# A change to a kernel

A Trainium2 kernel in raw Bass. Each change is traced through the code before it is run; then its result is given, and at the end why.

## The inputs

From the reference program:

~~~python
D_MODEL = 2048
BATCH = 1
SEQ = 256
DEPTH = 2
CHUNK = 64
Q_BLOCK = 128
N_A = DEPTH // 2
N_B = DEPTH - N_A
PLE_DIM = 256
RMS_EPS = 1e-6
NEG_INF = -1e30
SB_HEAD_DIM = 128
SB_HEADS = D_MODEL // SB_HEAD_DIM
SB_WIDTH = SB_HEADS * SB_HEAD_DIM
QK_NOPE_DIM = 128
QK_ROPE_DIM = 64
V_HEAD_DIM = 128
MLA_HEADS = D_MODEL // V_HEAD_DIM
Q_LORA_RANK = D_MODEL // 4
KV_LORA_RANK = D_MODEL // 4
MLA_WIDTH = MLA_HEADS * V_HEAD_DIM
QK_HEAD_DIM = QK_NOPE_DIM + QK_ROPE_DIM
ROPE_THETA = 10000.0
DEPTH_2 = 1
N_META = 16
MIX_WIDTH = D_MODEL
GLA_WIDTH = MIX_WIDTH // 2
POOL_WIDTH = MIX_WIDTH - GLA_WIDTH
GLA_HEADS = 4
GLA_DV = GLA_WIDTH // GLA_HEADS
GLA_DK = GLA_DV // 2
GLA_KW = GLA_HEADS * GLA_DK
GATE_RANK = 16
GATE_TAU = 16.0
POOL_WINDOWS = (2, 4, 8, 16)
POOL_GROUPS = len(POOL_WINDOWS)
POOL_GC = POOL_WIDTH // POOL_GROUPS
D_FF = 4 * D_MODEL
EPS = 1e-6
D_IN = 2 * GLA_KW + 2 * GLA_WIDTH + GATE_RANK + POOL_WIDTH
_drawn_inputs = setup_inputs
def setup_inputs(seed=0):
    out = dict(first_inputs(seed))
    for name, value in second_inputs(seed + 1).items():
        if name != "x":
            out[name + "_2"] = value
    return out
def setup_inputs(seed=0):
    import zlib
    import numpy as np
    out = dict(_drawn_inputs(seed))
    spreads = {}
    factors = {'norm1_w_2': 5.315,
     'gate_b_2': 6.104,
     'gla_norm_w_2': 8.0,
     'norm2_w_2': 14.298,
     'final_norm_w_2': 7.708,
     'pool_scale_2': 3.217}
    for name, (base, spread) in spreads.items():
        noise = np.random.default_rng([zlib.crc32(name.encode()), seed]).standard_normal(out[name].shape)
        drawn = base * np.exp(spread * noise) if base else spread * noise
        out[name] = __import__('jax').numpy.asarray(drawn.astype(out[name].dtype))
    for name, factor in factors.items():
        out[name] = (out[name] * factor).astype(out[name].dtype)
    return out
~~~

## The kernel

This version passes the check below. Parts that the changes do not touch are left out, as marked.

~~~python
from contextlib import ExitStack
import numpy as np
import concourse.bass as bass
from concourse import mybir
F32 = mybir.dt.float32
F32R = mybir.dt.float32r
ALU = mybir.AluOpType
ACT = mybir.ActivationFunctionType
AX = mybir.AxisListType.X
P = 128
SEQ = 256
TT = SEQ // P
D = 2048
KT = D // P
CH = 512
NCH = D // CH
QT = CH // P
EPS = 1e-6
NEG = -1e30
HEADS = 16
HD = 128
ROPE = 64
LORA = 512
LK = LORA // P
QHEAD = HD + ROPE
CHUNK = 64
META = 16
GLA_H = 4
DK = 128
DV = 256
GKW = GLA_H * DK
GRANK = 16
TAU = 16.0
WINDOWS = (2, 4, 8, 16)
PGC = 256
DFF = 4 * D
# ... lines 37 to 45 stand in the diff
LEN = SEQ + META
LPAD = 2 * META + SEQ
RING = 4
FIRST = {1: [2, 3], 2: [4], 3: [5], 4: [6], 5: [7]}
class Stage:
    def __init__(self, name, weight, chunks, units, kt, cols):
        self.name, self.weight, self.chunks, self.units, self.kt, self.cols = name, weight, chunks, units, kt, cols
        self.u0 = self.c0 = 0
def plan():
    deep = KT // 2
    st = [
        Stage("qk", "w_in_a", 8, deep, 2, CH), Stage("v", "w_in_a", 4, deep, 2, CH),
        Stage("g", "w_in_a", 4, deep, 2, CH), Stage("out_a", "w_out_a", 4, deep, 2, CH),
        Stage("ple0", "w_ple_proj", 4, 1, 2, CH), Stage("gate0", "w_ple_gate", 4, deep, 2, CH),
        Stage("ckv", "w_dkv", 2, deep, 2, KVC),
        Stage("cq", "w_in_b", 1, deep, 2, CH), Stage("uk", "w_uk", 8, 1, 4, 2 * HD), Stage("uv", "w_uv", 2, 2, 2, CH),
        Stage("uq", "w_uq", 1, 2, 2, 2 * QHEAD), Stage("uv2", "w_uv", 2, 2, 2, CH), Stage("attb", None, 11, 46, 2, CH),
        Stage("out_b", "w_out_b", 4, deep, 2, CH), Stage("ple1", "w_ple_proj", 4, 1, 2, CH),
        Stage("gate1", "w_ple_gate", 4, deep, 2, CH),
        Stage("q2", "w_in_2", 1, deep, 2, CH), Stage("k2", "w_in_2", 2, 4, 4, PGC), Stage("v2", "w_in_2", 4, 4, 4, PGC),
        Stage("pu", "w_in_2", 4, 4, 4, PGC), Stage("r2", "w_in_2", 2, deep, 2, CH),
        Stage("pool", "pool_w_2", 2, 1, 4, PGC), Stage("out2", "w_out_2", 4, deep, 2, CH),
# ... lines 68 to 72 left out
        s.u0, s.c0 = u, c
# ... lines 74 to 76 left out
def join(*hooks):
    return {u: [f for h in hooks for f in h.get(u, [])] for u in sorted({u for h in hooks for u in h})}
# ... lines 79 to 106 left out
def build(nc, w, const, out):
    S, units = plan()
    table, where = constants()
    ctx = ExitStack()
    with ctx:
# ... lines 112 to 119 left out
        KB = 1024
# ... lines 121 to 136 left out
        bhi = sb("bhi", [P, KT, SEQ], F32R, r1)
        blo = sb("blo", [P, KT, SEQ], F32R, r1 + 16 * KB)
# ... lines 139 to 146 left out
        gcol = sb("gcol", [P, P], F32, region(512))
# ... lines 148 to 157 left out
        mov = sb("mov", [P, TT, P // BLK, QT, BLK], F32, mov_at)
# ... lines 159 to 224 left out
        warm = sb("warm", [P, 2], F32, st_at + 896)
        acc = [[ctx.enter_context(nc.psum_tensor(f"acc{p}{t}", [P, CH], F32)) for t in range(TT)] for p in range(2)]
        tp = [ctx.enter_context(nc.psum_tensor(f"tp{p}", [P, CH], F32)) for p in range(2)]
        xb = [ctx.enter_context(nc.psum_tensor(f"xb{p}", [P, CH], F32)) for p in range(2)]
        def const_of(name, rows=P):
            a, n = where[name]
            return tab[0:rows, a:a + n]
        ident = const_of("ident")
        zeros = mov[:, 0, 0].rearrange("p f b -> p (f b)")
        GC = {"pre0": 0, "pre1": 16, "kv": 32, "norm1": 48, "norm2": 64, "kvl": 80, "ql": 84, "gla": 88, "pool": 90}
        RS = {"pre0": 0, "post": 1, "pre1": 2, "kvl": 3, "ql": 4, "norm1": 5, "norm2": 0, "final": 1, "norm2_sq": 3}
        sems = {}
        def sem(name):
            if name not in sems:
                sems[name] = ctx.enter_context(nc.semaphore(name))
            return sems[name]
        raw_full = [sem(f"raw_full{i}") for i in range(RING)]
        hi_done, lo_done = sem("hi_done"), sem("lo_done")
        unit_used = sem("unit_used")
        evac_act, evac_dve = sem("evac_act"), sem("evac_dve")
# ... lines 245 to 251 stand in the diff
        whole = ("gcol", "norms", "kr", "rsb", "qdec", "kend", "vT", "kvM")
        BATCH, n_all, n_split = {}, 0, 0
        for name, fs in order:
            for f in range(fs) if isinstance(fs, int) else fs:
                BATCH[name, f] = (n_all, n_split)
                n_all += 1
                n_split += 0 if name in whole else 1
        def shape_of(u):
            s = max((s for s in S.values() if s.u0 <= u), key=lambda s: s.u0)
            if s.name == "attb":
                c, k = (u - s.u0) // 6, (u - s.u0) % 6
                return s.kt, 2 * QHEAD if slot_units(c)[k][0] else CH
            return s.kt, s.cols
        def query_parts(slot):
            from_ = raw[:, slot, 0:4 * QHEAD].rearrange("p (k i c) -> p k i c", k=2, i=2)
            to = [a[:, slot, 0:4 * QHEAD].rearrange("p (k c) -> p k c", k=2) for a in (whi, wlo)]
            for part, at in ((slice(0, HD), slice(0, 2 * HD)), (slice(HD, QHEAD), slice(2 * HD, 2 * QHEAD))):
                yield (from_[:, :, :, part], *(a[:, :, at].rearrange("p k (i c) -> p k i c", i=2) for a in to))
        def norm_at(u):
            for name, key in (("ckv", "kv"), ("cq", "pre1")):
# ... lines 272 to 310 left out
        def _(sp):
# ... lines 312 to 355 left out
            for name in ("ple0", "gate0", "ckv", "cq", "uk", "uv", "uq", "uv2"):
# ... lines 357 to 384 left out
            sp.wait_ge(x_done, 16)
# ... lines 386 to 392 left out
            stage("out2")
# ... lines 394 to 403 left out
        def _(pe):
# ... lines 405 to 419 left out
            def operands(name, uu):
                if name == "mixed" and uu >= 4:
                    pe.wait_ge(sem("pool_split"), uu - 3)
                elif (name, uu // 2) in MOVED:
                    pe.wait_ge(sem("split_lo"), MOVED.index((name, uu // 2)) + 1)
# ... lines 425 to 453 left out
            def ready(name, f):
                j = f // 2
                if name == "x0":
                    pe.wait_ge(sem("x_first_in" if f == 0 else f"x_in{j}"), 16)
                elif name in X_DONE:
                    pe.wait_ge(x_done, X_DONE[name] + j + 1)
                elif name == "mixed":
                    evacuated(S["r2"].c0 + j)
                elif name == "x5":
                    pe.wait_ge(evac_dve, S["out2"].c0 + j + 1)
                else:
                    evacuated(S["g"].c0 + j if name == "ogA" else gate_chunk_at(j))
# ... lines 466 to 478 left out
            X_DONE = {"x1": 0, "x2": 4, "x3": 8, "x4": 12}
# ... lines 480 to 492 left out
            turn("x0", 0)
            fill(9)
            turn("x0", 1)
# ... lines 496 to 535 left out
            columns_of(0, need="x0", hooks=join(turns("x0", FIRST), {6 + l: [lambda l=l: turn_p(l)] for l in range(2)}))
# ... lines 537 to 550 left out
            def logits(c):
                if c == 0:
                    pe.wait_ge(sem("tab_in"), 16)
                    pe.wait_ge(tp_done, b[0])
                    pe.wait_ge(sem("qk_scaled"), 8)
# ... lines 556 to 595 left out
            def attention_of(n):
                return {uu: [lambda m=8 * n + uu: attention_part(m)] for uu in range(8)}
            for j in range(1, 4):
                product(S["v"], j, mhi, mlo, hooks=attention_of(j - 1))
            for j in range(4):
                hooks = attention_of(3 + j)
                if j == 3:
                    hooks = join(hooks, {6: [lambda: pe.wait_ge(sem("attA_o"), HEADS // 2)]}, turns("ogA", OG_EARLY))
# ... lines 604 to 607 left out
            def post(layer, y, x1, x2):
# ... lines 609 to 611 left out
                for j in range(4):
                    product(S[f"out_{ab}"], j, bhi, blo, need=y if j == 0 else None, free=gates_out if layer and j == 0 else None, hooks=turns(y, OG_LATE[y]) if j == 0 else {})
                for j in range(4):
                    product(S[f"ple{layer}"], j, phi[:, layer], plo[:, layer])
                    if j % 2:
                        for f in (j - 1, j):
                            turn(x1, f)
                for j in range(4):
                    hooks = {} if j else turns(x1, X1_LATE)
                    if layer and j == 3:
                        hooks = join(hooks, {6: [turn_meta]})
                    product(S[f"gate{layer}"], j, *((ahi, alo) if layer else (bhi, blo)), need=x1 if j == 0 else None, hooks=hooks)
            post(0, "ogA", "x1", "x2")
            product(S["ckv"], 0, ahi, alo, need="x2", hooks=turns("x2", LAST))
            product(S["ckv"], 1, ahi, alo)
            c = S["ckv"].c0
# ... lines 628 to 632 left out
            product(S["cq"], 0, ahi, alo, hooks=join({4: [kv_scaled]}, turns_staged("ckv", {5: [0, 1]}, c + 1, c), {7: [turn_k_rope]}))
            pe.wait_ge(tp_done, BATCH["ckv", 1][0] + 1)
# ... lines 635 to 702 left out
            for c in range(SLOTS):
                more = c + 1 < SLOTS
                for k, (query, uu) in enumerate(slot_units(c)):
# ... lines 706 to 711 left out
                    if not more and k == 2:
                        for f in range(2):
                            turn("ogB", f)
# ... lines 715 to 728 left out
            post(1, "ogB", "x3", "x4")
# ... lines 730 to 740 left out
            def latents():
                pe.wait_ge(tp_done, BATCH["x4", 7][0] + 1)
# ... lines 743 to 814 left out
            product(S["q2"], 0, x4hi, x4lo, need="x4", hooks=join(turns("x4", LAST), {7: [turn_rs]}))
# ... lines 816 to 861 left out
            product(S["r2"], 1, x4hi, x4lo, hooks=join({6: [heads_out]}, turns("mixed", MIXED_EARLY)))
# ... lines 863 to 885 left out
            for j in range(4):
                product(S["out2"], j, ahi, alo, need=None if j else "mixed", hooks={})
            def up(q, j):
# ... lines 889 to 892 left out
                elif j == 0:
                    evacuated(S["out2"].c0 + 2)
                elif j == 1:
                    pe.wait_ge(tp_done, b[0])
                    pe.wait_ge(sem("norm_ssum"), NORMS.index("norm2") + 1)
# ... lines 898 to 900 left out
                    else:
                        evacuated(S["out2"].c0 + 3)
                else:
                    pe.wait_ge(sem("up_z"), 4 * (n - 1))
                for uu in range(s.units):
                    if first_x:
                        for f in LAST.get(uu, []):
                            turn("x5", f)
                        operands("x5", uu)
# ... lines 910 to 958 left out
        def _(act):
            ptr = [0]
            def split_to(target, r=0):
                for u in range(ptr[0], target):
# ... lines 963 to 974 left out
                    else:
                        for k in range(kt):
                            c = slice(k * cols, (k + 1) * cols)
                            m = act.activation(whi[:, u % RING, c], raw[:, u % RING, c], ACT.Copy, scale=gcol[:, g + k:g + k + 1])
                        m.then_inc(hi_done, 1)
                ptr[0] = max(ptr[0], target)
            def along(s, j, hooks={}, r=0):
                for uu in range(s.units):
                    split_to(min(s.u0 + j * s.units + uu + 4, units), r)
                    for hook in hooks.get(uu, []):
                        hook()
            def his(name, dst, gain, plan):
                return {uu: [lambda f=f: hi_batch(name, f, dst, gain) for f in fs] for uu, fs in plan.items()}
            def hi_mixed(f):
# ... lines 989 to 991 left out
                for i in range(2):
                    g = GC["gla"] + i
                    m = act.activation(ahi[:, 2 * f + i, :], src[:, i, :], ACT.Copy, scale=gcol[:, g:g + 1])
# ... lines 995 to 999 left out
            def hi_batch(name, f, dst, gain=None, at=None):
# ... lines 1001 to 1005 left out
                else:
                    for i in range(2):
                        m = act.activation(dst[:, 2 * k + i, :], src[:, i, :], ACT.Copy, scale=gcol[:, gain + 2 * k + i:gain + 2 * k + i + 1])
                m.then_inc(tp_hi, 1)
            def bands_moved(name, c, q, par):
                if q == 0:
                    act.wait_ge(sem("flipped"), FLIPPED.index((name, c)) + 1)
                    if MOVED.index((name, c)):
                        act.wait_ge(sem("split_lo"), MOVED.index((name, c)))
                blocks = stg[:, par].rearrange("p t (f j b) -> p t f j b", f=QT, j=P // BLK)
                for i in range(P // BLK):
                    m = act.activation(mov[q * BLK:(q + 1) * BLK, :, i], blocks[i * BLK:(i + 1) * BLK, :, :, q, :], ACT.Copy)
                m.then_inc(sem("moved"), 1)
            def hi_moved(name, c, dst, gain=None):
                act.wait_ge(sem("moved"), P // BLK * (MOVED.index((name, c)) + 1))
                src = mov[:, :].rearrange("p t i f b -> p f (t i) b")
                to = dst[:, QT * c:QT * (c + 1), :].rearrange("p f (i b) -> p f i b", b=BLK)
                if gain is None:
                    m = act.activation(to, src, ACT.Copy)
                else:
                    for k in range(QT):
                        g = gain + QT * c + k
                        m = act.activation(to[:, k], src[:, k], ACT.Copy, scale=gcol[:, g:g + 1])
                m.then_inc(sem("split_hi"), 1)
# ... lines 1030 to 1038 left out
            def sqrt_of(norm, n=TT, width=D):
                act.wait_ge(sem("norm_ssum"), NORMS.index(norm) + 1)
# ... lines 1041 to 1047 left out
            for f in range(3):
                hi_batch("x0", f, mhi, GC["pre0"])
# ... lines 1050 to 1058 left out
            for uu in range(1, s.units):
                if uu < 6:
                    hi_batch("x0", uu + 2, mhi, GC["pre0"])
# ... lines 1062 to 1071 left out
            def qk_chunk(q, i=None):
                r = 0 if i is None else i * (2 * s.units)
                along(s, q, r=r)
# ... lines 1075 to 1109 left out
            def attention_of(n):
                def part(m):
                    c, r = m // 6, m % 6
                    if r == 1 and c < HEADS // 2:
                        if c:
                            act.wait_ge(sem("attA_lo"), c)
                        softplus_abs(c)
                    if r == 2 and 1 <= c <= HEADS // 2:
                        weights(c - 1)
                    if r == 2 and c < HEADS // 2:
                        softplus_exp(c)
                    if r == 3 and c < HEADS // 2:
                        softplus_log(c)
                    if r == 4 and c < HEADS // 2:
                        softplus_hi(c)
                return {uu: [lambda m=8 * n + uu: part(m)] for uu in range(8)}
# ... lines 1126 to 1130 left out
            for j in range(4):
                along(s, j, attention_of(j - 1) if j else {})
# ... lines 1133 to 1139 left out
            for j in range(4):
                along(s, j, join(attention_of(3 + j), his("ogA", bhi, None, OG_EARLY) if j == 3 else {}))
                ended(s, j)
                if j >= 2:
                    act.wait_ge(evac_dve, s.c0 + j - 1)
                silu_out(acc[(s.c0 + j) % 2], (s.c0 + j) % 2, "pre0")
            def meta_in():
                act.wait_ge(sem("meta_in"), 16)
                for i in range(4):
                    n = sq[0]
                    sq[0] += 1
                    act.wait_ge(sem("squares"), n - 1)
                    act.activation(xb[n % 2][0:META, 0:CH], metax[0:META, i * CH:(i + 1) * CH], ACT.Square,
                                   accum_out=ssqM[0:META, i:i + 1]).then_inc(sem("squares"), 1)
                act.wait_ge(sem("meta_scaled"), 1)
                act.activation(lhi[:, :, 0:META], scaledM[:, :, :], ACT.Copy).then_inc(tp_hi, 1)
                act.wait_ge(sem("latents_in"), 32)
                act.activation(gwT[:, :, 0:GRANK], graw[:, :, :], ACT.Copy).then_inc(sem("latents_hi"), 1)
            def meta_root():
                act.wait_ge(sem("metan_ssum"), 1)
                act.activation(rootM[0:META, :], ssumM[0:META, :], ACT.Sqrt, scale=1.0 / D, bias=eps[0:META, 0:1]).then_inc(sem("metan_root"), 1)
            def og_hi(y):
                hooks = {}
                if (y, 2) in MOVED:
                    hooks = join(hooks, {1: [lambda: hi_moved(y, 2, bhi)]})
                if (y, 3) in FLIPPED:
                    hooks = join(hooks, {1 + 2 * q: [lambda q=q: bands_moved(y, 3, q, 1)] for q in range(2)}, {4: [lambda: hi_moved(y, 3, bhi)]})
                return hooks
            def post(layer, y, x1, x2, gain, norms):
                s = S[f"out_{'ab'[layer]}"]
                for j in range(4):
                    p = (s.c0 + j) % 2
                    along(s, j, join(his(y, bhi, None, OG_LATE[y]), og_hi(y)) if j == 0 else {})
                    ended(s, j)
                    act.wait_ge(sem("squares"), sq[0])
                    if j:
                        act.wait_ge(evac_act, s.c0 + j)
                    act.activation(xb[0][:, 0:CH], acc[p][0][:, :], ACT.Square, accum_out=ssq[:, 0, j:j + 1]).then_inc(sem("post_squared"), 1)
                    act.wait_ge(sem("post_gained"), 4 * layer + j + 1)
                    act.activation(xb[1][:, 0:CH], acc[p][1][:, :], ACT.Square, accum_out=ssq[:, 1, j:j + 1]).then_inc(evac_act, 1)
                    if j == 2:
                        act.activation(root[:, TT:TT + 1], eps_col, ACT.Sqrt).then_inc(sem("sqrt_ready"), 1)
                act.wait_ge(sem("sqrt_ready"), layer + 1)
                act.wait_ge(evac_act, s.c0 + 4)
                sqrt_of(f"post{layer}")
                s = S[f"ple{layer}"]
                for j in range(4):
                    p = (s.c0 + j) % 2
                    split_to(s.u0 + j + 4)
                    if j % 2:
                        for f in (j - 1, j):
                            hi_batch(x1, f, ahi if layer else bhi)
# ... lines 1192 to 1196 left out
                for j in range(4):
                    c, p = s.c0 + j, (s.c0 + j) % 2
                    def last_squares(j=j):
                        act.wait_ge(x_done, 8 * layer + 4 + j)
                        squares(norms, j - 1, x)
                    hooks = join({4: [last_squares]}, {6: [lambda j=j: hi_moved(x2, j - 1, x4hi if layer else ahi, gain)]}) if j else join(his(x1, ahi if layer else bhi, None, X1_LATE), {q: [lambda q=q: bands_moved(x1, 3, q, 1)] for q in range(2)},
                                                                    {3: [lambda: hi_moved(x1, 3, ahi if layer else bhi)]})
                    along(s, j, join(hooks, {6: [meta_in], 7: [meta_root]}) if layer and j == 3 else hooks)
# ... lines 1205 to 1208 left out
            def x_norm(layer, norms, junk=None):
                act.wait_ge(x_done, 8 * layer + 8)
                squares(norms, 3, x, junk)
                sqrt_of(norms)
            post(0, "ogA", "x1", "x2", None, "pre1")
# ... lines 1214 to 1218 left out
            s = S["ckv"]
            p = s.c0 % 2
            along(s, 0, join(his("x2", ahi, None, LAST), {5: [lambda: x_norm(0, "pre1")]}))
# ... lines 1222 to 1224 left out
            along(s, 1)
# ... lines 1226 to 1233 left out
            along(s, 0, his("ckv", kvhi, GC["kvl"], {5: [0, 1]}))
# ... lines 1235 to 1238 left out
            for j in range(s.chunks):
# ... lines 1240 to 1243 left out
                along(s, j)
# ... lines 1245 to 1247 left out
            def values_out(name, j, at, hooks={}):
                s = S[name]
                along(s, j, hooks)
# ... lines 1251 to 1276 left out
            along(S["uq"], 0)
# ... lines 1278 to 1282 left out
            for c in range(SLOTS):
                for query, uu in slot_units(c):
# ... lines 1285 to 1292 left out
                    if c == SLOTS - 1 and uu % 4 == 2:
                        for f in range(2):
                            hi_batch("ogB", f, bhi)
# ... lines 1296 to 1311 left out
            post(1, "ogB", "x3", "x4", GC["norm1"], "norm1")
# ... lines 1313 to 1316 left out
            along(s, 0, join(his("x4", x4hi, GC["norm1"], LAST), {5: [queries_norm]}))
# ... lines 1318 to 1349 left out
            def columns(name, j, dst, hooks={}):
                s = S[name]
                along(s, j, hooks)
# ... lines 1353 to 1380 left out
            for j in range(2):
                p = (s.c0 + j) % 2
                along(s, j, join({0: [lambda: hi_pooled(3)]}, his_mixed(MIXED_EARLY)) if j else
# ... lines 1384 to 1389 left out
            for j in range(2):
                c = s.c0 + j
                split_to(s.u0 + j + 1 + 3)
                for g in range(2):
# ... lines 1394 to 1397 left out
                    for i in range(2):
                        n = GC["pool"] + 4 * j + 2 * g + i
                        m = act.activation(zP[j][:, 2 * g + i, :], pool_bank(j, g)[i][:, SEQ:], ACT.Copy, scale=gcol[:, n:n + 1])
# ... lines 1401 to 1415 left out
            s = S["out2"]
            for j in range(4):
# ... lines 1418 to 1420 left out
                along(s, j, join({4: [last_squares]}, {6: [lambda j=j: hi_moved("x5", j - 1, x5hi, GC["norm2"])]}) if j else {2 * i + g: [lambda i=i, g=g: hi_pool(i, g)] for i in range(2) for g in range(2)})
                added(s, j)
            def x5_norm():
                act.wait_ge(evac_dve, S["out2"].c0 + 4)
                squares("norm2", 3, x, acc[(S["out2"].c0 + 3) % 2][0])
# ... lines 1426 to 1432 left out
            for q in range(DFF // D):
                s = S[f"up{q}"]
                for j in range(4):
                    if j:
                        hooks = up_his(4 * q + j - 1)
                    else:
                        hooks = {} if q else join(his("x5", x5hi, GC["norm2"], LAST), {4: [x5_norm]})
# ... lines 1440 to 1442 left out
                    along(s, j, hooks)
# ... lines 1444 to 1453 left out
                for j in range(4):
                    along(s, j, {} if j else up_his(4 * q + 3))
# ... lines 1456 to 1472 left out
        def _(dve):
            ptr = [0]
            def split_to(target, r=0):
                for u in range(ptr[0], target):
# ... lines 1477 to 1487 left out
                    else:
                        for k in range(kt):
                            c = slice(k * cols, (k + 1) * cols)
                            m = dve.scalar_tensor_tensor(out=wlo[:, u % RING, c], in0=raw[:, u % RING, c], scalar=gcol[:, g + k:g + k + 1],
# ... lines 1492 to 1494 left out
            def along(s, j, hooks={}, r=0, ahead={}):
                for uu in range(s.units):
                    for hook in ahead.get(uu, []):
                        hook()
                    split_to(min(s.u0 + j * s.units + uu + 4, units), r)
                    for hook in hooks.get(uu, []):
                        hook()
            def los(name, hi, lo, gain, plan):
                return {uu: [lambda f=f: lo_batch(name, f, hi, lo, gain) for f in fs] for uu, fs in plan.items()}
            def copies(name, dst, plan):
                return {uu: [lambda f=f: copy_batch(name, f, dst[:, 2 * f:2 * f + 2, :]) for f in fs] for uu, fs in plan.items()}
            def ended(s, j, r=0):
                dve.wait_ge(unit_used, s.u0 + (j + 1) * s.units + r)
            def bank(n):
                return tp[n % 2][:, :].rearrange("p (i t) -> p i t", i=2)
            def lo_batch(name, f, hi, lo, gain=None):
                n, k = BATCH[name, f]
                dve.wait_ge(tp_hi, k + 1)
                tiles = slice(2 * f, 2 * f + 2)
                if gain is None:
                    m = dve.tensor_tensor(lo[:, tiles, :], bank(n), hi[:, tiles, :].bitcast(F32), ALU.subtract)
                else:
                    for i in range(2):
                        g = gain(f, i) if callable(gain) else gain + 2 * f + i
                        m = dve.scalar_tensor_tensor(out=lo[:, 2 * f + i, :], in0=bank(n)[:, i, :], scalar=gcol[:, g:g + 1],
                                                     in1=hi[:, 2 * f + i, :].bitcast(F32), op0=ALU.mult, op1=ALU.subtract)
                m.then_inc(tp_done, 1)
            def flipped(src, c, par):
                for t in range(TT):
                    m = dve.transpose(stg[:, par, t, :], src[:, t, c * CH:(c + 1) * CH])
                m.then_inc(sem("flipped"), 1)
# ... lines 1526 to 1532 stand in the diff
                m.then_inc(sem("moved"), 1)
            def moves(name, c):
                return {1 + q: [lambda q=q: blocks_turned(name, c, q)] for q in range(P // BLK)}
            def lo_moved(name, c, hi, lo, gain=None):
                dve.wait_ge(sem("split_hi"), MOVED.index((name, c)) + 1)
                src = mov[:, :].rearrange("p t i f b -> p f (t i) b")
                from_hi, to = (a[:, QT * c:QT * (c + 1), :].rearrange("p f (i b) -> p f i b", b=BLK) for a in (hi, lo))
                if gain is None:
                    m = dve.tensor_tensor(to, src, from_hi.bitcast(F32), ALU.subtract)
                else:
                    for k in range(QT):
                        g = gain + QT * c + k
                        m = dve.scalar_tensor_tensor(out=to[:, k], in0=src[:, k], scalar=gcol[:, g:g + 1], in1=from_hi[:, k].bitcast(F32),
                                                     op0=ALU.mult, op1=ALU.subtract)
                m.then_inc(sem("split_lo"), 1)
            def copy_batch(name, f, dst, r=0):
                n = BATCH[name, f][0]
                dve.wait_ge(tp_full, n + 1 + r)
                dve.tensor_copy(dst, bank(n)).then_inc(tp_done, 1)
            def scaled(dst, src, norm, t):
# ... lines 1553 to 1556 left out
            def inverse_root(norm):
                dve.wait_ge(sem("norm_root"), NORMS.index(norm) + 1)
# ... lines 1559 to 1566 left out
            def norms_out(name, a, b_):
                n = BATCH[name, 0][0]
                dve.wait_ge(tp_full, n + 1)
                dve.tensor_copy(gcol[:, a:b_], tp[n % 2][:, a:b_]).then_inc(tp_done, 1)
            norms_out("gcol", 0, 16)
            dve.wait_ge(tp_done, 1)
            for f in range(3):
                lo_batch("x0", f, mhi, mlo, GC["pre0"])
# ... lines 1575 to 1582 left out
            for uu in range(1, s.units):
                if uu < 6:
                    lo_batch("x0", uu + 2, mhi, mlo, GC["pre0"])
                else:
                    n, k = BATCH["p", uu - 6]
                    dve.wait_ge(tp_hi, k + 1)
                    dve.tensor_tensor(plo[:, uu - 6], bank(n), phi[:, uu - 6].bitcast(F32), ALU.subtract).then_inc(tp_done, 1)
                split_to(s.u0 + uu + 3)
            norm_of("pre0")
            dve.wait_ge(sem("pre0_rs"), 1)
            s = S["qk"]
            tiles = [[acc[0][0], acc[0][1], acc[1][0], acc[1][1]], [xb[0], xb[1], tp[0], tp[1]]]
            dve.wait_ge(sem("ident_in"), 16)
            for t in range(TT):
                m = scaled(diagA[:, t, :], ident, "pre0", t)
            m.then_inc(sem("pre0_diag"), 1)
            def qk_scaled(q, i=None):
                dve.wait_ge(evac_dve, q + 1 if i is None else q + 1 + i * 2)
                at = QT * q if i is None else QT * q + i * 8
                dve.tensor_tensor(qkT[:, bass.ds(at, QT), :], qkT[:, bass.ds(at, QT), :], rsA[:, None, :].to_broadcast((P, QT, SEQ)),
                                  ALU.mult).then_inc(sem("qk_scaled"), 1)
            def rs_row_out():
                dve.wait_ge(sem("rsA_full"), 1)
                dve.tensor_copy(rsA[:, :], acc[0][0][:, 0:SEQ]).then_inc(sem("rsA_out"), 1)
                dve.wait_ge(sem("rsA_out"), 1)
# ... lines 1608 to 1614 stand in the diff
                    at = QT * q + ct if i is None else QT * q + ct + i * 8
                    row = qkT[:, bass.ds(at, 1), :]
                    m = dve.tensor_tensor(row, row, tiles[q % 2][ct][:, 0:SEQ].rearrange("p (o t) -> p o t", o=1), ALU.add)
                m.then_inc(evac_dve, 1)
            qk_chunk(0)
            qk_chunk(1)
            with dve.Fori(0, 3) as i:
                first = ptr[0]
                for q in (2, 3):
                    qk_chunk(q, i)
            ptr[0] = first + 3 * 2 * s.units
            def scores_out_a(c):
                dve.wait_ge(sem("attA_logits"), c + 1)
                dve.wait_ge(sem("tab_in"), 16)
                if c >= 2:
                    dve.wait_ge(sem("attA_out"), c - 1)
                for i in range(2):
                    dve.scalar_tensor_tensor(out=zA[:, c % 2, i, :], in0=xb[i][:, 0:3 * P], scalar=HD ** -0.5, in1=const_of("strict_neg"),
                                             op0=ALU.mult, op1=ALU.add).then_inc(sem("attA_z"), 1)
            def softplus(c):
                dve.wait_ge(sem("attA_t"), 3 * (c + 1))
# ... lines 1636 to 1650 left out
            def attention_of(n):
                def part(m):
                    c, r = m // 6, m % 6
                    if r == 0 and 2 <= c <= HEADS // 2:
                        outputs_out(c - 2)
                    if r == 0 and c < HEADS // 2:
                        scores_out_a(c)
                    if r == 2 and 1 <= c <= HEADS // 2:
                        less_sums(c - 1)
                    if r == 4 and c < HEADS // 2:
                        softplus_lo(c)
                    if r == 4 and c == HEADS // 2:
                        outputs_out(c - 1)
                return {uu: [lambda m=8 * n + uu: part(m)] for uu in range(8)}
            def softplus_of(n):
                return {uu: [lambda c=(8 * n + uu) // 6: softplus(c)] for uu in range(8) if (8 * n + uu) % 6 == 4 and (8 * n + uu) // 6 < HEADS // 2}
            s = S["v"]
            for j in range(4):
                along(s, j, ahead=softplus_of(j - 1) if j else {}, hooks=attention_of(j - 1) if j else {2: [lambda: qk_scaled(7)], 6: [lambda: norms_out("norms", 16, 98)]})
                ended(s, j)
                scaled(vA[:, 1, j * CH:(j + 1) * CH], acc[(s.c0 + j) % 2][1][:, :], "pre0", 1).then_inc(evac_dve, 1)
            def gated(c, p, j, outputs_done, n):
                dve.wait_ge(evac_act, c + 1)
                dve.wait_ge(outputs_done, n)
                cols = slice(j * CH, (j + 1) * CH)
# ... lines 1676 to 1682 stand in the diff
            rsM = rs[0:META, 7, 0:1]
            def meta_in():
                n, k = BATCH["meta", 0]
                dve.wait_ge(tp_full, n + 1)
                dve.tensor_tensor(scaledM[:, :, :], tp[n % 2][:, 0:KT * META].rearrange("p (k m) -> p k m", m=META),
                                  gcol[:, GC["norm1"]:GC["norm1"] + KT][:, :, None].to_broadcast((P, KT, META)), ALU.mult).then_inc(sem("meta_scaled"), 1)
                dve.wait_ge(tp_hi, k + 1)
                dve.tensor_tensor(llo[:, :, 0:META], scaledM[:, :, :], lhi[:, :, 0:META].bitcast(F32), ALU.subtract).then_inc(tp_done, 1)
                dve.wait_ge(sem("latents_hi"), 1)
                dve.tensor_tensor(gwT[:, :, GRANK:], graw[:, :, :], gwT[:, :, 0:GRANK].bitcast(F32), ALU.subtract).then_inc(sem("latents_lo"), 1)
                sq[0] += 4
                dve.wait_ge(sem("squares"), sq[0] + 6)
                dve.tensor_reduce(ssumM[0:META, :], ssqM[0:META, :], AX, ALU.add).then_inc(sem("metan_ssum"), 1)
            def meta_rs():
                dve.wait_ge(sem("metan_root"), 1)
                dve.reciprocal(rsM, rootM[0:META, :]).then_inc(sem("metan_rs"), 1)
            def og_lo(y):
                hooks = {}
                if (y, 2) in MOVED:
                    hooks = join(hooks, {1: [lambda: lo_moved(y, 2, bhi, blo)]})
                if (y, 3) in FLIPPED:
                    hooks = join(hooks, {2 * q - 3: [lambda q=q: blocks_turned(y, 3, q)] for q in (2, 3)}, {4: [lambda: lo_moved(y, 3, bhi, blo)]})
                return hooks
            def post(layer, y, x1, x2, gain, norms):
                s = S[f"out_{'ab'[layer]}"]
                for j in range(4):
                    p = (s.c0 + j) % 2
                    along(s, j, join(los(y, bhi, blo, None, OG_LATE[y]), og_lo(y)) if j == 0 else {})
                    ended(s, j)
                    if j == 0:
                        dve.wait_ge(sem(f"post_in{layer}"), 16)
                    cols = slice(j * CH, (j + 1) * CH)
                    dve.tensor_tensor(nat[:, 1, cols], acc[p][1][:, :], gains[:, cols], ALU.mult).then_inc(sem("post_gained"), 1)
                    dve.wait_ge(sem("post_squared"), 4 * layer + j + 1)
                    dve.tensor_tensor(nat[:, 0, cols], acc[p][0][:, :], gains[:, cols], ALU.mult).then_inc(evac_dve, 1)
                dve.wait_ge(evac_act, s.c0 + 4)
                dve.tensor_reduce(ssum[:, 0:TT], ssq[:, :, 0:4], AX, ALU.add).then_inc(sem("norm_ssum"), 1)
                inverse_root(f"post{layer}")
                dve.wait_ge(evac_dve, s.c0 + 4)
                dve.wait_ge(sem(f"post{layer}_rs"), 1)
                s = S[f"ple{layer}"]
                for j in range(4):
                    cols = slice(j * CH, (j + 1) * CH)
                    for t, done in enumerate((evac_dve, x_done)):
                        dve.scalar_tensor_tensor(out=x[:, t, cols], in0=nat[:, t, cols], scalar=rs[:, RS["post"], t:t + 1],
                                                 in1=x[:, t, cols], op0=ALU.mult, op1=ALU.add).then_inc(done, 1)
                    if j % 2:
                        for f in (j - 1, j):
                            lo_batch(x1, f, *((ahi, alo) if layer else (bhi, blo)))
                    split_to(s.u0 + j + 4)
                dve.wait_ge(x_done, 8 * layer + 4)
                flipped(x, 3, 1)
                s = S[f"gate{layer}"]
                for j in range(4):
                    c, p = s.c0 + j, (s.c0 + j) % 2
                    hooks = join(moves(x2, j - 1), {6: [lambda j=j: lo_moved(x2, j - 1, x4hi if layer else ahi, x4lo if layer else alo, gain)]}) if j else join(los(x1, ahi if layer else bhi, alo if layer else blo, None, X1_LATE),
                                                                    {q - 1: [lambda q=q: blocks_turned(x1, 3, q)] for q in (2, 3)},
                                                                    {3: [lambda: lo_moved(x1, 3, ahi if layer else bhi, alo if layer else blo)]})
                    along(s, j, join(hooks, {6: [meta_in], 7: [meta_rs]}) if layer and j == 3 else hooks)
# ... lines 1742 to 1745 left out
                    dve.tensor_tensor(x[:, :, cols], x[:, :, cols], pp[:, :, cols], ALU.add).then_inc(x_done, 1)
            post(0, "ogA", "x1", "x2", None, "pre1")
            s = S["ckv"]
            p = s.c0 % 2
            along(s, 0, join(los("x2", ahi, alo, None, LAST), {5: [lambda: norm_of("pre1")]}))
# ... lines 1751 to 1753 left out
            along(s, 1)
# ... lines 1755 to 1765 left out
            n = BATCH["kr", 0][0]
# ... lines 1767 to 1782 left out
            def roped_keys():
                dve.wait_ge(sem("tab_in"), 16)
                dve.wait_ge(evac_act, S["ckv"].c0 + 2)
                dve.wait_ge(evac_dve, S["ckv"].c0 + 2)
# ... lines 1787 to 1796 left out
            along(s, 0, join(los("ckv", kvhi, kvlo, GC["kvl"], {5: [0, 1]}), {2: [roped_keys], 7: [k_rope_out]}))
# ... lines 1798 to 1803 left out
            for j in range(s.chunks):
# ... lines 1805 to 1810 left out
                along(s, j)
# ... lines 1812 to 1814 left out
            def values_out(name, j, at, hooks={}):
                s = S[name]
                along(s, j, hooks)
# ... lines 1818 to 1859 left out
            along(S["uq"], 0)
# ... lines 1861 to 1866 left out
            for c in range(SLOTS):
                more = c + 1 < SLOTS
                scores_out(c)
                for k, (query, uu) in enumerate(slot_units(c)):
# ... lines 1871 to 1879 left out
                    if not more and k == 2:
                        for f in range(2):
                            lo_batch("ogB", f, bhi, blo)
# ... lines 1883 to 1887 left out
            post(1, "ogB", "x3", "x4", GC["norm1"], "norm1")
# ... lines 1889 to 1900 left out
            along(s, 0, join(los("x4", x4hi, x4lo, GC["norm1"], LAST), {5: [queries_norm], 7: [rs_out]}))
# ... lines 1902 to 1916 left out
            def columns(name, j, first, second, done, hooks={}):
                s = S[name]
                c = s.c0 + j
                along(s, j, hooks)
# ... lines 1921 to 2025 left out
            along(S["r2"], 0, {0: [lambda: pooled(0)], 2: [lambda: lo_pooled(0), lambda: pooled(1)],
                               4: [lambda: lo_pooled(1), lambda: pooled(2)], 6: [lambda: lo_pooled(2), lambda: pooled(3)]})
            along(S["r2"], 1, join({0: [lambda: lo_pooled(3)], 1: [lambda: heads_gated(0)]},
                                   los("mixed", ahi, alo, mixed_gain, MIXED_EARLY)))
            heads_gated(1)
            s = S["pool"]
            for j in range(2):
                c = s.c0 + j
                for g in range(2):
# ... lines 2035 to 2038 left out
                    for i in range(2):
                        n, z = GC["pool"] + 4 * j + 2 * g + i, zP[j][:, 2 * g + i, :]
                        m = dve.scalar_tensor_tensor(out=z, in0=pool_bank(j, g)[i][:, 0:SEQ], scalar=gcol[:, n:n + 1], in1=z,
# ... lines 2042 to 2052 left out
            def added(s, j):
# ... lines 2054 to 2056 left out
                x0, x1 = (x[:, t, j * CH:(j + 1) * CH] for t in range(TT))
                dve.tensor_tensor(x0, x0, stg[:, p, 0, :], ALU.add)
                dve.tensor_tensor(x1, x1, acc[p][1][:, :], ALU.add).then_inc(evac_dve, 1)
            for j in range(4):
                along(S["out2"], j, join(moves("x5", j - 1), {6: [lambda j=j: lo_moved("x5", j - 1, x5hi, x5lo, GC["norm2"])]}) if j else
                      {2 * i + g: [lambda i=i, g=g: lo_pool(i, g)] for i in range(2) for g in range(2)})
                added(S["out2"], j)
# ... lines 2064 to 2075 left out
            for q in range(DFF // D):
                s = S[f"up{q}"]
                for j in range(4):
# ... lines 2079 to 2081 left out
                    else:
                        hooks = {} if q else join(los("x5", x5hi, x5lo, GC["norm2"], LAST), {4: [norm2_squared]})
                    along(s, j, hooks)
# ... lines 2085 to 2092 left out
                for j in range(4 if q < DFF // D - 1 else 3):
                    along(s, j, {} if j else up_los(4 * q + 3))
# ... lines 2095 to 2106 left out
            along(s, 3)
# ... lines 2108 to 2129 left out
        def _(pool):
# ... lines 2131 to 2135 left out
            pool.wait_ge(x_done, 16)
# ... lines 2137 to 2163 left out
~~~

## The check

Each version is built for the chip and then run in the instruction-level simulator with its race detector on. The run must end, and the outputs must be finite and agree with the reference within bounds. A version can fail by a data race, a semaphore race, a deadlock, NaN or inf, wrong values, a read of memory that it has not written, or a refusal by the build. The simulator fills memory that was never written with NaN and refuses most reads of bytes that still belong to an earlier tile. The race detector takes semaphore waits and drains, with what follows from them, as order. Queue order serves between TensorE's matmuls and transposes, except in the row-tile case below; on another engine it does not order a compute instruction's write after an earlier compute instruction's read, whatever the distance. It also counts as data races, when nothing orders them, two engines on one PSUM bank and 32-partition quadrant, reads included; two matmuls from different row tiles of one tiling mode into one bank and quadrant; and two Pool instructions in which different Q7 cores both read or both write the same 16 partitions, the cores being counted from each operand's start partition. A wait on an engine's compute instruction covers its earlier compute instructions. Most reads of SBUF or PSUM bytes last written under another tensor's name are refused, padding included.

## Change 1, to the kernel above

~~~diff
--- before.py
+++ after.py
@@ -37,9 +37,9 @@
 LAST = {4: [6, 7]}
 BLK = 32
 FLIPPED = [("ogA", 3), ("x1", 3), ("ogB", 3), ("x3", 3)]
-MOVED = [(name, c) for name, cs in (("ogA", [3]), ("x1", [3]), ("x2", [0, 1, 2]), ("ogB", [3]), ("x3", [3]), ("x4", [0, 1, 2]), ("x5", [0, 1, 2])) for c in cs]
+MOVED = [(name, c) for name, cs in (("ogA", [2, 3]), ("x1", [3]), ("x2", [0, 1, 2]), ("ogB", [3]), ("x3", [3]), ("x4", [0, 1, 2]), ("x5", [0, 1, 2])) for c in cs]
 X1_LATE = {1: [4, 5]}
-OG_EARLY, OG_LATE = {6: [0, 1]}, {"ogA": {0: [2, 3], 2: [4, 5]}, "ogB": {0: [2, 3], 2: [4, 5]}}
+OG_EARLY, OG_LATE = {6: [0, 1]}, {"ogA": {0: [2, 3]}, "ogB": {0: [2, 3], 2: [4, 5]}}
 MIXED_EARLY = {7: [0, 1]}
 UNIT = 1024
 KVC = (LORA + ROPE) // 2
@@ -245,7 +245,7 @@
         tp_full, tp_hi, tp_done = sem("tp_full"), sem("tp_hi"), sem("tp_done")
         x_done = sem("x_done")
         NORMS = ("pre0", "post0", "pre1", "kvl", "ql", "post1", "norm1", "norm2")
-        order = [("gcol", 1), ("x0", 8), ("p", 2), ("norms", 1), ("ogA", [0, 1, 2, 3, 4, 5]), ("x1", 6), ("x2", [6, 7]), ("ckv", 2), ("kr", 1),
+        order = [("gcol", 1), ("x0", 8), ("p", 2), ("norms", 1), ("ogA", [0, 1, 2, 3]), ("x1", 6), ("x2", [6, 7]), ("ckv", 2), ("kr", 1),
                  ("cq", 2), ("ogB", [0, 1, 2, 3, 4, 5]), ("x3", 6), ("meta", 1),
                  ("x4", [6, 7]), ("rsb", 1), ("qdec", 2), ("kend", 2),
                  ("vT", 4), ("kvM", 1), ("mixed", 4), ("x5", [6, 7])]
@@ -1526,7 +1526,7 @@
             def blocks_turned(name, c, q):
                 src = nat if name.startswith("og") else x
                 if q == 0:
-                    dve.wait_ge(x_done if name != "x5" else evac_dve, {"x2": 5, "x4": 13, "x5": S["out2"].c0 + 1}[name] + c)
+                    dve.wait_ge(x_done if name in ("x2", "x4") else evac_dve, {"ogA": S["g"].c0 + 1, "x2": 5, "x4": 13, "x5": S["out2"].c0 + 1}[name] + c)
                 for i in range(P // BLK):
                     m = dve.transpose(mov[q * BLK:(q + 1) * BLK, :, i],
                                       src[i * BLK:(i + 1) * BLK, :, c * CH:(c + 1) * CH].rearrange("p t (f j b) -> p t f j b", f=QT, j=P // BLK)[:, :, :, q, :])
@@ -1608,7 +1608,7 @@
                 qk_scaled(0)
             def qk_chunk(q, i=None):
                 r = 0 if i is None else i * (2 * s.units)
-                along(s, q, {7: [rs_row_out]} if q == 1 else {3: [lambda: qk_scaled(q - 1, i)]} if q else {}, r)
+                along(s, q, {6: [rs_row_out]} if q == 1 else {3: [lambda: qk_scaled(q - 1, i)]} if q else {}, r)
                 for ct in range(QT):
                     n = QT * q + ct + 1
                     dve.wait_ge(sem("qk_lo_out"), n if i is None else n + i * 8)
@@ -1676,7 +1676,8 @@
                 dve.tensor_tensor(nat[:, :, cols], nat[:, :, cols], stg[:, p, :, :], ALU.mult).then_inc(evac_dve, 1)
             s = S["g"]
             for j in range(4):
-                along(s, j, ahead=softplus_of(3 + j), hooks=join(attention_of(3 + j), los("ogA", bhi, blo, None, OG_EARLY) if j == 3 else {}))
+                along(s, j, ahead=softplus_of(3 + j), hooks=join(attention_of(3 + j), join(los("ogA", bhi, blo, None, OG_EARLY),
+                                                                             {2 * q + 1: [lambda q=q: blocks_turned("ogA", 2, q)] for q in range(P // BLK)}) if j == 3 else {}))
                 gated(s.c0 + j, (s.c0 + j) % 2, j, sem("attA_o"), 2 * (j + 1))
             dve.wait_ge(evac_dve, s.c0 + 4)
             flipped(nat, 3, 1)
~~~

### Trace

1. The hunks in order.
- H1: `MOVED` gains `("ogA", 2)` at index 0, so every later index rises by 1. `OG_LATE["ogA"]` loses `2: [4, 5]`. This touches `mov`, `moved`, `split_hi`, `split_lo`, `bhi`, `blo`.
- H2: `order` drops ogA batches 4 and 5. Later `BATCH` numbers fall by 2. This touches `tp_full`, `tp_hi`, `tp_done`, `tp[n % 2]`.
- H3: `blocks_turned` accepts "ogA" and waits on `evac_dve >= S["g"].c0 + 1 + c` at q = 0.
- H4: `rs_row_out` moves from unit 7 to unit 6 of qk chunk 1. It reads `acc[0][0]`, writes `rsA`, and uses `rsA_full` and `rsA_out`.
- H5: DVE runs `blocks_turned("ogA", 2, q)` at units 1, 3, 5, 7 of g chunk 3. It reads `nat[:, :, 1024:1536]` and writes `mov`.

2. H2, batch numbers. ogA starts at n = 1 + 8 + 2 + 1 = 12. x1 started at 18 and now starts at 16, so bank parity is unchanged. PE `turns`, ACT `his` and DVE `los` all take `OG_EARLY` {0, 1} and `OG_LATE` {2, 3}: four batches, matching `order`. The printed waits use `BATCH[...]`, so they follow the new numbers. Batches 4 and 5 covered k-tiles 8 to 11, which equals `QT * 2 : QT * 3` in `hi_moved(y, 2, bhi)`. Coverage of `bhi` and `blo` stays complete.

3. H1, the `moved` count. `hi_moved` waits for `4 * (index + 1)`.
- (ogA, 2): four increments from H5 give 4, and the wait is 4.
- (ogA, 3): two from ACT `bands_moved` (units 1 and 3) and two from DVE (q = 2 at unit 1, q = 3 at unit 3) give 8, and the wait is 8.
- x1 chunk 3 then waits for 12.

Can the wait for 4 be met by another mix of increments? ACT's increments come after `hi_moved(y, 2)` in its own stream, and `bands_moved` q = 0 also waits `split_lo >= 1`. DVE's q = 2 increment follows `lo_moved(y, 2)`, which waits `split_hi >= 1`, since `join` keeps the first dictionary's hook first. Only DVE's four increments can reach 4.

4. H3, the read of `nat`. Chunk starts are qk 0, v 8, g 12, so `S["g"].c0 = 12` and the wait is 12 + 1 + 2 = 15. `gated` for j = 2 (c = 14) makes the 15th `evac_dve` increment, consistent with the passing `wait_ge(evac_dve, s.c0 + 4)` = 16 after j = 3. It stands earlier in DVE's stream than g chunk 3, so the wait is satisfiable and orders the reads after the write of columns 1024:1536. `outputs_out(7)` runs at m = 52 (unit 4), and `gated` j = 3 needs `attA_o >= 8` for columns 1536:2048, outside the range read. The body of `outputs_out` is left out.

5. H5, the transpose as an instruction. Each one reads `nat[i*32:(i+1)*32]` and writes `mov[q*32:(q+1)*32, :, i]` in 32-wide blocks. It has one SBUF input and an SBUF output, and the Trainium skill ("VectorE: DVE Perf Modes") gives DVE transposes as 32×32 blocks into SBUF. The operands are legal. Neighbours at units 1, 3, 5, 7 are `split_to` on `wlo`, `outputs_out(6)` at m = 48, `less_sums(7)` at m = 50, `outputs_out(7)` at m = 52 and `lo_batch` at unit 6, and none of the printed ones names `mov`.

6. H5, who else uses `mov`'s bytes at that time? This is the main suspicion. The first printed write of `mov` moves from out_a chunk 0 (formerly `bands_moved`, after `flipped`) to g chunk 3 unit 1, that is m = 49, c = 8, while attention A is still finishing: `weights(7)` at m = 50 and `outputs_out(7)` at m = 52. `mov` sits at an explicit address `mov_at`, and `zeros = mov[:, 0, 0]` aliases it. The lines that place other tensors near `mov_at`, and the readers of `zeros`, are left out. The only printed hint is `fill(9)` at the start of PE's stream. If that is the reader of `zeros`, DVE's waits on `unit_used` cover it long before m = 49. The printed lines show no access to `mov` during attention A.

7. Reuse of `mov` between chunk 2 and chunk 3.
- Readers of chunk 2 are `hi_moved` (ACT) and `lo_moved` (DVE).
- ACT overwrites `mov[0:64]` after `split_lo >= 1`, which follows `lo_moved`, which follows `split_hi >= 1`. Both reads are ordered before these writes.
- DVE's `blocks_turned("ogA", 3, 2)` writes `mov[64:96]` directly after `lo_moved(y, 2, bhi, blo)` in the same hook list at unit 1. The wait in `blocks_turned` is under `if q == 0`, so q = 2 has none.

8. Following that pair. `lo_moved` issues `dve.tensor_tensor(to, src, from_hi..., ALU.subtract)` with `src = mov[:, :]` on all 128 partitions, then increments `split_lo`. The next DVE instruction is `dve.transpose(mov[64:96, :, 0], ...)`. No `wait_ge` stands between them: `join(los(...), og_lo(y))` has only `{0: [2, 3]}` from `los`, so unit 1 holds just these two hooks. The printed code shows the whole body of `blocks_turned`, and it contains no other wait. The check states that on an engine other than TensorE, queue order does not order a write after an earlier read. DVE never waits on `split_lo` in the printed code. The read of `mov[64:96]` and the overwrite are unordered on every schedule. In the passing code this pair did not arise, because `(y, 2)` was in `MOVED` for neither ogA nor ogB, and other moves are separated by waits on `x_done` or `evac_dve`, which DVE itself raises after `lo_moved`.

9. Is ACT's read of chunk 2 ordered against that DVE write? Yes: `lo_moved` waited `split_hi >= 1` first. The race is DVE against itself only.

10. Deadlock in out_a chunk 0? PE `operands("ogA", 4)` waits `split_lo >= 1`, raised at DVE unit 1, whose `split_to` needs only ring slots freed by earlier units. Unit 6 waits `split_lo >= 2`, raised at unit 4. `hi_moved` overwrites `bhi` tiles 8 to 11 at out_a unit 1, no earlier than batches 0 to 3 write the same tensor. No cycle appears.

11. H4. `rs_row_out` keeps its wait on `rsA_full`, but it now precedes the `split_to` of unit 7. A cycle would need PE to raise `rsA_full` only after a unit that split feeds. That split covers unit u0 + 8 + 7 + 3 = u0 + 18, in chunk 2. PE's line raising `rsA_full` is left out. The PSUM read is still guarded by the same semaphore.

12. Weighing. Steps 6 and 11 rest on omitted lines and show no fault in the printed ones. Step 8 is certain from the printed lines: an unordered write after read on `mov[64:96]` at out_a chunk 0, unit 1. The forecast is a data race reported there.

Verdict before the run: it fails with a data race (chance of passing: 10 in 100).

### Result

The version failed with a data race.

~~~text
RaceCondition: Single-core race (core 0)
WRITE(mov_76) without proper synchronization with prior op READ(mov_76) which is DVE instruction #288, but this WRITE is only synchronized with DVE instructions through #281.
Prior Instruction I-16866 : DVE TensorTensor wait:S[split_hi]>=1 out=[dt.float32r@blo_59_set+2048:[[4096, 128], [1, 1024]]] in=[dt.float32@mov_76_set:[[1024, 128], [32, 4], [128, 8], [1, 32]], dt.float32@bhi_58_set+2048:[[4096, 128], [1, 1024]]] op=AluOpType.subtract  update:S[split_lo]++1
Current Instruction I-16867 : DVE StreamTranspose out=[dt.float32@mov_76_set+65536:[[1024, 32], [512, 2], [1, 128]]] in=[dt.float32@nat_53_set+1600:[[4096, 32], [2048, 2], [128, 4], [1, 32]]] 
~~~

## Trying a fix

Step 8 found it: DVE #288, I-16866, is the `lo_moved` read of `mov`; I-16867, synchronized only through #281, is the `mov+65536` transpose, q = 2. The repair must make DVE wait there for the preceding `split_lo`; one wait in `blocks_turned` serves every flipped chunk.

~~~diff
--- before.py
+++ after.py
@@ -1528,4 +1528,6 @@
                 if q == 0:
                     dve.wait_ge(x_done if name in ("x2", "x4") else evac_dve, {"ogA": S["g"].c0 + 1, "x2": 5, "x4": 13, "x5": S["out2"].c0 + 1}[name] + c)
+                elif q == 2 and (name, c) in FLIPPED:
+                    dve.wait_ge(sem("split_lo"), MOVED.index((name, c)))
                 for i in range(P // BLK):
                     m = dve.transpose(mov[q * BLK:(q + 1) * BLK, :, i],
~~~

For `(ogA, 3)` the index is 1, so q = 2 waits for the increment of `lo_moved("ogA", 2)`, and q = 3 follows that wait. The other flipped chunks wait for counts that DVE's own earlier instructions raise, so no cycle arises and no count changes. The simulation already passed the first transposes into `mov`; the remaining risk is a later fault in left-out code that depends on the shortened batch list. Chance of passing: 88 in 100.

The patched version passed the check.

The pass confirms that the wait orders the overwrite after the read; the patched version was not run on a chip. It cures the fault with a real semaphore order and keeps every line of the change. The word "must" above was too strong: by the check's rule a drain between the two instructions would also order them. For x1, ogB and x3 chunk 3 the wait is redundant, since printed DVE waits already cover them. No other printed place needs mending.

## Why change 1 failed

The check's rule decides: off TensorE, queue order does not order a write after an earlier read. Before the change `(ogA, 3)` was index 0, so no `lo_moved` preceded it.

By the Trainium skill ("VectorE: DVE Perf Modes"), in a model, a Vector instruction whose output starts in another quadrant than the last one waits for earlier ones to finish. This transpose does, so harm on a chip is unlikely (not run).

The trace in hindsight. Step 8 decided it and named the exact pair. One clause there is true but given without its lines: "other moves are separated by waits on `x_done` or `evac_dve`". For q = 2 and 3, `blocks_turned` had no such wait itself, so the wait had to stand earlier in DVE's stream. For ogB chunk 3 the printed `dve.wait_ge(evac_dve, S["ckv"].c0 + 2)` in `roped_keys` stands after the last `lo_moved` of x2 and before the overwrite. For x1 and x3 chunk 3 it is `dve.wait_ge(evac_dve, s.c0 + 4)` in `post`.

Steps 6 and 11 rested on left-out lines. The patched version keeps the early writes to `mov` in g chunk 3 and `rs_row_out` at unit 6, and it passed, so the check finds no fault in either.

To carry over. When a staging buffer gains an extra round of use, check that a semaphore wait or a drain orders each overwrite after the previous round's last reads, also when reader and writer are both on DVE. The wait may be for a later compute instruction of the reader's engine, as with the `evac_dve` waits above. Check waits that sit under a condition such as `if q == 0` against every call that skips it.
